# Two-layer transformer encoder with grouped-query attention and a top-two expert layer

A Trainium2 kernel in raw Bass, and a series of changes to it. Each change is traced through the code, then its result is given.

The kernel runs two encoder layers over 256 tokens of width 1024, with one instruction stream per engine and explicit semaphores between them. In each layer the tensor engine transposes x, forms queries, keys and values, and computes attention scores in sixteen duos; the vector engine takes maxima and scales, and the scalar engine does squares, roots and exponentials. The expert layer picks two of sixteen experts per token, gathers up to 64 tokens per expert by matmul, and works through eight pairs of experts, scattering into banks 0 to 3 of `ps`; a flag starts extra rounds when an expert has more than 64 tokens. In the main round, expert weights stream into `ring` and `attw`, even and odd pairs using separate buffers except `ring_w2(1)`, which both share. Counts such as `w1_used` and `w2_used` tell the loading queue when a buffer may be overwritten, and `even_landed`, `odd_landed` and `last_landed` tell the tensor engine when its weights are there.

## The inputs

The reference program's inputs, by name, type and shape:

~~~text
x: float32 [1, 256, 1024]
ln_mix: float32 [2, 1024]
w_qkv: float32 [2, 1024, 1536]
q_norm: float32 [2, 64]
k_norm: float32 [2, 64]
w_o: float32 [2, 1024, 1024]
rel_bias: float32 [16, 32]
sinks: float32 [1, 16]
ln_ffn: float32 [2, 1024]
w_group: float32 [2, 1024, 4]
w_expert: float32 [2, 1024, 16]
w1: float32 [2, 16, 1024, 512]
w3: float32 [2, 16, 1024, 512]
w2: float32 [2, 16, 512, 1024]
~~~

## The kernel

This version passes the check below. Parts that the changes do not touch are left out, as marked.

~~~python
from contextlib import ExitStack
import concourse.bass as bass
import numpy as np
from concourse import mybir
F32 = mybir.dt.float32
I32 = mybir.dt.int32
ALU = mybir.AluOpType
ACT = mybir.ActivationFunctionType
AX = mybir.AxisListType.X
P = 128
D = 1024
SEQ = 256
TT = SEQ // P
KB = D // P
DEPTH = 2
HEADS, KV_HEADS, HD = 16, 4, 64
NQ, NKV = HEADS * HD, KV_HEADS * HD
QKV = NQ + 2 * NKV
SCALE = HD ** -0.5
EPS = 1e-6
NEG = -1e30
WINDOW = 128
BUCKETS = 32
GROUPS, PER_GROUP = 4, 4
EXPERTS = GROUPS * PER_GROUP
DE = 512
FB = DE // P
PAIRS = EXPERTS // 2
SLOTS = 64
ROUNDS = SEQ // SLOTS
UNIT = 4096
LOGITS = GROUPS + EXPERTS
REL = 2 * SEQ
STEPS = 2 * TT
SLICES = 2 * STEPS
DUOS = 2 * SLICES
# ... lines 37 to 60 left out
def encoder(nc, x, ln_mix, w_qkv, q_norm, k_norm, w_o, rel_bias, sinks, ln_ffn, w_group, w_expert,
            w1, w3, w2, table, spread, out):
    with ExitStack() as ctx:
        def sb(name, shape, dt=F32):
            return ctx.enter_context(nc.sbuf_tensor(name, shape, dt))
        def sem(name):
            return ctx.enter_context(nc.semaphore(name))
        x_sb = sb("x_sb", [P, TT, D])
        ring = sb("ring", [P, 6, UNIT])
        attw = sb("attw", [P, 5, UNIT])
        work = sb("work", [P, UNIT])
        TABLE = table.shape[1]
        consts = sb("consts", [P, TABLE])
        ones = sb("ones", [P, P])
        ropet = sb("ropet", [P, 2, 2, TT, HD])
        wr = sb("wr", [P, KB, LOGITS])
        gqk = sb("gqk", [P, DEPTH, 2, HD])
        gains = sb("gains", [P, 2 * DEPTH, KB])
        sink = sb("sink", [P, HEADS])
        stat = sb("stat", [P, 70])
        posm = sb("posm", [P, TT, EXPERTS])
        comb = sb("comb", [P, TT, EXPERTS])
        flag = sb("flag", [P, DEPTH], I32)
        ps = ctx.enter_context(nc.psum_tensor("ps", [P, 8, 512], F32))
        bias_dram = nc.dram_tensor("bias_rows", (HEADS, REL), F32, kind="Internal").ap()
        o = 0
        ident, o = consts[:, o:o + P], o + P
        flip, o = consts[:, o:o + P], o + P
        before, o = consts[:, o:o + P], o + P
# ... lines 90 to 92 left out
        def ring_w13(which, e):
            return ring[:, 2 * which + e, :].rearrange("p (k f) -> p k f", k=KB)
        def ring_w2(e):
            return ring[:, 4 + e, :].rearrange("p (k f) -> p k f", k=FB)
        wqkv = [attw[:, u, :].rearrange("p (k f) -> p k f", k=KB) for u in range(3)]
        wo = attw[:, 3:5, :].rearrange("p u f -> p (u f)").rearrange("p (b f) -> p b f", b=KB)
        def odd_w13(which, e):
            return attw[:, 2 * which + e, :].rearrange("p (k f) -> p k f", k=KB)
        def odd_w2(e):
            return ring_w2(1) if e else attw[:, 4, :].rearrange("p (k f) -> p k f", k=FB)
# ... lines 103 to 146 left out
        squared, ms_ready, root_ready, rstd_ready = sem("squared"), sem("ms_ready"), sem("root_ready"), sem("rstd_ready")
        xt_done, xt_copied = sem("xt_done"), sem("xt_copied")
        qkv_done, sq_done, hms_ready, hroot_ready = sem("qkv_done"), sem("sq_done"), sem("hms_ready"), sem("hroot_ready")
        qkn_ready, turned, turn_copied = sem("qkn_ready"), sem("turned"), sem("turn_copied")
        scored, max_ready, exp_done, p_ready = sem("scored"), sem("max_ready"), sem("exp_done"), sem("p_ready")
        pt_done, pt_copied, pv_done, o_copied = sem("pt_done"), sem("pt_copied"), sem("pv_done"), sem("o_copied")
        wo_done, attn_added = sem("wo_done"), sem("attn_added")
        logits_done, exp_in, exp_out, sel_ready = sem("logits_done"), sem("exp_in"), sem("exp_out"), sem("sel_ready")
        pos_done, routed, flag_ready = sem("pos_done"), sem("routed"), sem("flag_ready")
        moe_out_dve, moe_out_act = sem("moe_out_dve"), sem("moe_out_act")
        dve_step, act_step = sem("dve_step"), sem("act_step")
        class MoeSems:
            def __init__(self, tag, credit):
                self.pg_built = sem(tag + "pg_built")
                self.pc_built = sem(tag + "pc_built")
                self.gathered = sem(tag + "gathered")
                self.xg_copied = sem(tag + "xg_copied")
                self.pc_turned = sem(tag + "pc_turned")
                self.pct_copied = sem(tag + "pct_copied")
# ... lines 166 to 179 left out
        SMALL = 16 * 5
# ... lines 181 to 183 left out
        def more_rounds(eng, L):
            eng.wait_ge(flag_ready, L + 1)
            return eng.value_load(flag[0:1, L:L + 1], min_val=0, max_val=1) > 0
        block = ctx.enter_context(nc.Block())
        @block.sync
        def _(sp):
            def load_wqkv(L, u):
                c = (NQ, 0, 512)[u]
                src = w_qkv[L].rearrange("(k p) f -> p k f", p=P)[:, :, c:c + 512]
                if u == 0:
                    for kh in range(2):
                        sp.dma_start(wqkv[u][:, 4 * kh:4 * kh + 4, :], src[:, 4 * kh:4 * kh + 4, :]).then_inc(wkv_landed[kh], 16)
                else:
                    sp.dma_start(wqkv[u], src).then_inc(wq_landed[u - 1], 16)
            def load_wo(L, a):
                wov = w_o[L].rearrange("(a c j d) f -> c d a j f", a=2, c=2, j=4)
                for c in range(2):
                    sp.dma_start(wo[HD * c:HD * c + HD, 4 * a:4 * a + 4, :], wov[c, :, a]).then_inc(wo_landed, 16)
            def load_unit(L, pair, u, landed, dst=None):
                view = (w1v, w3v, w2v)[u // 2]
                if dst is None:
                    dst = ring_w2(u % 2) if u >= 4 else ring_w13(u // 2, u % 2)
                sp.dma_start(dst, view[L, 2 * pair + u % 2]).then_inc(landed, 16)
            def load_even(L, pair, us):
                for u in us:
                    load_unit(L, pair, u, even_landed[u])
            def load_odd(L, pair, us):
                for u in us:
                    load_unit(L, pair, u, odd_landed[u], odd_w2(0) if u == 4 else odd_w13(u // 2, u % 2))
            def load_over(L, i, load_pair):
                n = PAIRS * L + i + 1
                sp.wait_ge(main.w1_used, n)
                load_pair(L, i + 2, (0, 1))
                sp.wait_ge(main.w3_used, n)
                load_pair(L, i + 2, (2, 3))
                sp.wait_ge(main.w2_used, 2 * n)
                load_unit(L, i + 1, 5, last_landed)
                load_pair(L, i + 2, (4,))
            xv = x.rearrange("b (t p) d -> p (b t) d", p=P)
            sp.dma_start(x_sb[:, 0, :], xv[:, 0, :]).then_inc(x_landed[0], 16)
            sp.dma_start(gain_rows[0:DEPTH * KB, :], ln_mix.rearrange("l (k p) -> (l k) p", p=P)).then_inc(turn_landed, 16)
            sp.dma_start(rel_rows, rel_bias).then_inc(turn_landed, 16)
            sp.dma_start(x_sb[:, 1, :], xv[:, 1, :]).then_inc(x_landed[1], 16)
            load_wqkv(0, 0)
            load_wqkv(0, 1)
            sp.wait_ge(bias_copied, 1)
# ... lines 230 to 233 left out
            load_even(0, 0, range(5))
            load_unit(0, 0, 5, last_landed)
            for L in range(DEPTH):
                n = PAIRS * (L + 1)
                sp.wait_ge(qkv_done, 6 * (L + 1))
                load_odd(L, 1, (2,))
                sp.wait_ge(pv_done, SLICES * (L + 1))
                load_odd(L, 1, (0, 1))
                sp.wait_ge(wo_done, 4 * (L + 1))
                load_odd(L, 1, (3, 4))
                with sp.Fori(0, PAIRS // 2 - 1) as j:
                    load_over(L, 2 * j, load_even)
                    load_over(L, 2 * j + 1, load_odd)
                sp.wait_ge(main.w2_used, 2 * (n - 1))
                load_unit(L, PAIRS - 1, 5, last_landed)
                if L + 1 < DEPTH:
                    sp.wait_ge(main.w1_used, n)
                    load_wqkv(L + 1, 0)
                    load_wqkv(L + 1, 1)
                    sp.wait_ge(main.w3_used, n)
                    load_wqkv(L + 1, 2)
                    load_wo(L + 1, 0)
                    sp.wait_ge(main.w2_used, 2 * n)
                    load_wo(L + 1, 1)
                with sp.If(more_rounds(sp, L)):
                    with sp.Fori(0, ROUNDS - 1) as r:
                        with sp.Fori(0, PAIRS) as i:
                            sp.wait_ge(extra[L].w2_used, r * (2 * PAIRS) + 2 * i + 1)
                            for u in range(6):
                                load_unit(L, i, u, extra_landed[L])
                    sp.wait_ge(extra[L].scattered, (ROUNDS - 1) * PAIRS)
                if L + 1 < DEPTH:
                    load_even(L + 1, 0, range(5))
# ... lines 267 to 276 left out
        def _(pool):
            def load_router(L):
                pool.dma_start(wr[:, :, 0:GROUPS], w_group[L].rearrange("(k p) g -> p k g", p=P)).then_inc(wr_landed, 16)
                pool.dma_start(wr[:, :, GROUPS:LOGITS], w_expert[L].rearrange("(k p) g -> p k g", p=P)).then_inc(wr_landed, 16)
            for L in range(DEPTH):
                for w, g in enumerate((q_norm, k_norm)):
# ... lines 283 to 290 left out
            for u in range(DUOS):
# ... lines 292 to 295 left out
                if u >= 4:
                    pool.wait_ge(max_ready, DUOS + u - 3)
                start = h * REL + P - P * tt
                tile = bass.AP(tensor=bias_dram.tensor, offset=start, ap=[[1, P], [REL, 2], [1, SEQ]])
                pool.dma_start(bias_sb[b], tile).then_inc(bias_landed[b], 16)
        @block.scalar
        def _(act):
# ... lines 303 to 321 left out
            for L in range(DEPTH):
                square_x(2 * L)
                if L == 0:
                    act.wait_ge(bias_made, 1)
                    act.copy(bias_rows, ps[0:HEADS, 3, 0:REL]).then_inc(bias_copied, 1)
                for g in range(6):
                    nh = KV_HEADS if g < 2 else 8
# ... lines 329 to 335 left out
                    act.activation(sq[:, 0:nh * HD], ps[:, g, 0:nh * HD], ACT.Square).then_inc(sq_done, 1)
                    act.wait_ge(hms_ready, 6 * L + g + 1)
                    act.activation(hr[:, 0:nh], hm[:, 0:nh], ACT.Sqrt).then_inc(hroot_ready, 1)
                    if g == 3:
                        act.wait_ge(turned, 5 * L + 1)
                        act.copy(kT.rearrange("p a t -> p (a t)"), ps[:, 6, :]).then_inc(turn_copied, 1)
                    if g == 4:
                        act.wait_ge(turned, 5 * L + 2)
                        act.copy(qT[:, 0, 0].rearrange("p j q -> p (j q)"), ps[:, 7, :]).then_inc(turn_copied, 1)
                for n, (a, tt) in enumerate(((0, 1), (1, 0), (1, 1))):
                    act.wait_ge(turned, 5 * L + 3 + n)
                    act.copy(qT[:, a, tt].rearrange("p j q -> p (j q)"), ps[:, 6 + n % 2, :]).then_inc(turn_copied, 1)
                def copy_probs(u):
                    v, c = divmod(u, 2)
                    act.wait_ge(pt_done, DUOS * L + u + 1)
                    if v >= 2:
                        act.wait_ge(pv_done, SLICES * L + v - 1)
                    act.copy(pT[v % 2][:, c],
                             ps[:, 4 + u % 2, :].rearrange("p (t q) -> p t q", t=TT)).then_inc(pt_copied, 1)
                for u in range(DUOS):
                    act.wait_ge(max_ready, DUOS * L + u + 1)
                    if u >= 4:
                        act.wait_ge(pt_done, DUOS * L + u - 3)
                    for h in range(2):
                        src, scale = (ps[:, u % 4, 256 * h:256 * h + 256], SCALE) if L == 0 else (prob[:, u % 4, h, :], 1.0)
                        last = act.activation(prob[:, u % 4, h, :], src, ACT.Exp, bias=nb[:, u % 2, h:h + 1],
                                              scale=scale, accum_out=sm[:, u % 2, h:h + 1])
                    if L == 1:
                        last = act.activation(se[:, u % 2, :], sd[:, u % 2, :], ACT.Exp)
                    last.then_inc(exp_done, 1)
                    if u >= 2:
                        copy_probs(u - 2)
                copy_probs(DUOS - 2)
                copy_probs(DUOS - 1)
                square_x(2 * L + 1)
                for n in range(2):
                    act.wait_ge(exp_in, 2 * L + n + 1)
                    if n == 0:
                        act.activation(rt[8][:, 0:TT * GROUPS], rt[8][:, 0:TT * GROUPS], ACT.Exp).then_inc(exp_out, 1)
                    else:
                        act.activation(rt[9][:, 0:TT], rt[9][:, 0:TT], ACT.Exp).then_inc(exp_out, 1)
                def moe_pair(m, R, i):
                    n = PAIRS * R + i
                    act.wait_ge(m.w1_used, n + 1)
                    act.activation(h_sb, ps[:, 6, :], ACT.Silu).then_inc(m.silu_done, 1)
                    act.wait_ge(m.ht_done, n + 1)
                    act.copy(hT.rearrange("p k s -> p (k s)"), ps[:, 6, :]).then_inc(m.ht_copied, 1)
                    act.wait_ge(m.pc_turned, n + 1)
                    act.copy(pcT.rearrange("p t c -> p (t c)"), ps[:, 5, 0:TT * P]).then_inc(m.pct_copied, 1)
                    act.wait_ge(m.w2_used, 2 * n + 2 + m.credit)
                    act.copy(y_sb[:, 512:1024], ps[:, 5, :]).then_inc(m.y1_copied, 1)
                with act.Fori(0, PAIRS) as i:
                    moe_pair(main, L, i)
                with act.If(more_rounds(act, L)):
                    with act.Fori(0, ROUNDS - 1) as r:
                        with act.Fori(0, PAIRS) as i:
                            moe_pair(extra[L], r, i)
                    act.wait_ge(extra[L].scattered, (ROUNDS - 1) * PAIRS)
                act.wait_ge(main.scattered, PAIRS * (L + 1))
                for half in range(2):
                    act.copy(x_sb[:, 1, 512 * half:512 * half + 512], ps[:, 2 + half, :]).then_inc(moe_out_act, 1)
        @block.vector
        def _(dve):
            steps = [0]
            def step(ins):
                steps[0] += 1
                ins.then_inc(dve_step, 1)
                dve.wait_ge(dve_step, steps[0])
            dve.memset(ones[:, :], 1.0)
            dve.memset(rel_t[BUCKETS:BUCKETS + 1, :], NEG).then_inc(consts_set, 1)
            dve.wait_ge(gains_turned, 1)
            dve.tensor_copy(gains.rearrange("p n k -> p (n k)"), ps[:, 0, 0:2 * DEPTH * KB]).then_inc(gains_ready, 1)
            dve.tensor_copy(rel_t[0:BUCKETS, :], ps[0:BUCKETS, 0, 64:64 + HEADS]).then_inc(gains_ready, 1)
            dve.wait_ge(gains_ready, 2)
            def make_rotary_tables():
                dve.wait_ge(small_landed, SMALL)
                dve.wait_ge(table_landed, 16)
                for w in range(2):
                    g = gqk[:, 0, w, :].rearrange("p (a f s) -> p a f s", a=2, f=2)
                    for tt in range(TT):
                        for f in range(2):
                            dve.tensor_tensor(ropet[:, w, 0, tt, :].rearrange("p (a f s) -> p a f s", a=2, f=2)[:, :, f, :],
                                              g[:, :, f, :], rope_raw[:, 0, tt], ALU.mult)
                            ins = dve.scalar_tensor_tensor(
                                ropet[:, w, 1, tt, :].rearrange("p (a f s) -> p a f s", a=2, f=2)[:, :, f, :],
                                g[:, :, 1 - f, :], -1.0 if f == 0 else 1.0, rope_raw[:, 1, tt], ALU.mult, ALU.mult)
                ins.then_inc(rope_ready, 1)
                dve.wait_ge(rope_ready, 1)
            def mean_square(n):
                dve.wait_ge(squared, TT * (n + 1))
                dve.tensor_scalar(ms, ssq, 1.0 / D, EPS, ALU.mult, ALU.add).then_inc(ms_ready, 1)
            def inverse_rms(n):
                dve.wait_ge(root_ready, n + 1)
                dve.reciprocal(rstd, root).then_inc(rstd_ready, 1)
                dve.wait_ge(rstd_ready, n + 1)
            def copy_xt(n, only=None):
                for tt in range(TT) if only is None else [only]:
                    for kh in range(2):
                        dve.wait_ge(xt_done, 4 * n + 2 * tt + kh + 1)
                        g = gains[:, n // 2 + DEPTH * (n % 2), 4 * kh:4 * kh + 4].unsqueeze(2).broadcast_to([P, 4, P])
                        dve.tensor_tensor(xT[:, 4 * kh:4 * kh + 4, P * tt:P * tt + P],
                                          ps[:, 4 + 2 * tt + kh, :].rearrange("p (k q) -> p k q", k=4), g,
                                          ALU.mult).then_inc(xt_copied, 1)
            def head_norm(L, g):
                tt, part = g % 2, g // 2
                nh = KV_HEADS if part == 0 else 8
                w = nh * HD
                dve.wait_ge(sq_done, 6 * L + g + 1)
                step(dve.tensor_reduce(hs[:, 0:nh], sq[:, 0:w].rearrange("p (h d) -> p h d", h=nh), AX, ALU.add))
                dve.tensor_scalar(hm[:, 0:nh], hs[:, 0:nh], ms_r2[:, tt:tt + 1], EPS, ALU.mult, ALU.add).then_inc(hms_ready, 1)
                dve.wait_ge(hroot_ready, 6 * L + g + 1)
                step(dve.reciprocal(hrq[:, 0:nh], hr[:, 0:nh]))
                step(dve.tensor_scalar(hs[:, 0:nh], hrq[:, 0:nh], rstd[:, tt:tt + 1], None, ALU.mult))
                heads = lambda ap: ap[:, 0:w].rearrange("p (h d) -> p h d", h=nh)
                step(dve.tensor_tensor(heads(t0), heads(ps[:, g, :]), hs[:, 0:nh].unsqueeze(2).broadcast_to([P, nh, HD]), ALU.mult))
                if part == 0:
                    dve.wait_ge(qkv_done, 6 * L + 2)
                    dve.tensor_scalar(vv[:, tt, :], ps[:, g, 256:512], rstd[:, tt:tt + 1], None, ALU.mult)
                    dst = kn[:, tt, :].rearrange("p (h d) -> p h d", h=nh)
                    shaped = lambda ap: ap[:, 0:w].rearrange("p (h d) -> p h d", h=nh)
                else:
                    slot = 2 * (part - 1) + tt
                    if slot >= 2:
                        dve.wait_ge(turned, 5 * L + slot)
                    dst = qn[:, slot % 2, :].rearrange("p (j c d) -> p c j d", j=4, c=2)
                    shaped = lambda ap: ap[:, 0:w].rearrange("p (c j d) -> p c j d", j=4, c=2)
                which = 0 if part else 1
                if L == 0:
                    C, S = ropet[:, which, 0, tt, :], ropet[:, which, 1, tt, :]
# ... lines 465 to 473 left out
                else:
# ... lines 475 to 480 left out
                    ins.then_inc(qkn_ready, 1)
            def duo_max(L, u):
                bank = ps[:, u % 4, :].rearrange("p (h k) -> p h k", h=2)
                dve.wait_ge(scored, DUOS * L + u + 1)
                if L == 0:
                    step(dve.tensor_reduce(mx[:, u % 2, :], bank, AX, ALU.max))
                    dve.tensor_scalar(nb[:, u % 2, :], mx[:, u % 2, :], -SCALE, None, ALU.mult).then_inc(max_ready, 1)
                    return
                s, b = divmod(u, 4)
                h0 = 8 * (s % 2) + 4 * (b % 2) + 2 * (b // 2)
                dve.wait_ge(bias_landed[b], 16 * (s + 1))
                if u >= 4:
                    dve.wait_ge(pt_done, DUOS * L + u - 3)
                for h in range(2):
                    ins = dve.tensor_tensor_reduce(prob[:, b, h, :], bank[:, h, :], bias_sb[b][:, h, :], SCALE,
                                                   sink[:, h0 + h:h0 + h + 1], ALU.add, ALU.max, mx[:, u % 2, h:h + 1])
                step(ins)
                step(dve.tensor_tensor(sd[:, u % 2, :], sink[:, h0:h0 + 2], mx[:, u % 2, :], ALU.subtract))
                dve.tensor_scalar(nb[:, u % 2, :], mx[:, u % 2, :], -1.0, None, ALU.mult).then_inc(max_ready, 1)
            def duo_scale(L, u):
                dve.wait_ge(exp_done, DUOS * L + u + 1)
                total = sm[:, u % 2, :]
                if L == 1:
                    step(dve.tensor_tensor(rs[:, u % 2, :], total, se[:, u % 2, :], ALU.add))
                    total = rs[:, u % 2, :]
                step(dve.reciprocal(rc[:, u % 2, :], total))
                for h in range(2):
                    ins = dve.tensor_scalar(prob[:, u % 4, h, :], prob[:, u % 4, h, :], rc[:, u % 2, h:h + 1], None, ALU.mult)
                ins.then_inc(p_ready, 1)
                dve.wait_ge(p_ready, DUOS * L + u + 1)
            def copy_o(L, s):
                tt, a = divmod(s, 2)
                dve.wait_ge(pv_done, SLICES * L + 2 * s + 2)
                dve.tensor_copy(oT[:, 4 * a:4 * a + 4, P * tt:P * tt + P],
                                ps[:, 6 + s % 2, :].rearrange("p (j q) -> p j q", j=4)).then_inc(o_copied, 1)
            E = EXPERTS
            by_tile = lambda n, w: rt[n][:, 0:TT * w].rearrange("p (t w) -> p t w", t=TT)
            lg8, top_g, le, off, lm, top_e = (by_tile(0, 8), by_tile(1, 8), by_tile(2, E), by_tile(3, E), by_tile(4, E),
                                              by_tile(5, 8))
            oh1, sel, eg, e12 = by_tile(6, E), by_tile(7, E), by_tile(8, GROUPS), rt[9][:, 0:TT]
            oh2, sum_g, first_w, second_w, oh_sum = by_tile(10, E), rt[11][:, 0:TT], rt[12][:, 0:TT], rt[12][:, 8:8 + TT], rt[13][:, 0:E]
            at_g = top_at[:, 0:8 * TT].rearrange("p (t w) -> p t w", t=TT)
            at_e = top_at[:, 8 * TT:16 * TT].rearrange("p (t w) -> p t w", t=TT)
            def choose(L):
                step(dve.memset(lg8, NEG))
                dve.wait_ge(logits_done, L + 1)
                logit = ps[:, 4, 0:TT * LOGITS].rearrange("p (t w) -> p t w", t=TT)
                dve.tensor_copy(lg8[:, :, 0:GROUPS], logit[:, :, 0:GROUPS])
                step(dve.tensor_copy(le, logit[:, :, GROUPS:LOGITS]))
                for vals, top, at in ((lg8, top_g, at_g), (lm, top_e, at_e)):
                    for tt in range(TT):
                        ins = dve.max(top[:, tt, :], vals[:, tt, :])
                    step(ins)
                    for tt in range(TT):
                        ins = dve.max_index(at[:, tt, :], top[:, tt, :], vals[:, tt, :])
                    step(ins)
                    if vals is lg8:
                        for tt in range(TT):
                            ins = dve.tensor_scalar(off[:, tt, :], group_no, at[:, tt, 0:1], NEG, ALU.not_equal, ALU.mult)
                        step(ins)
                        step(dve.tensor_tensor(lm, le, off, ALU.add))
                for tt in range(TT):
                    ins = dve.tensor_scalar(oh1[:, tt, :], slot_no[:, 0:E], at_e[:, tt, 0:1], None, ALU.is_equal)
                step(ins)
                for tt in range(TT):
                    ins = dve.scalar_tensor_tensor(sel[:, tt, :], slot_no[:, 0:E], at_e[:, tt, 1:2], oh1[:, tt, :],
                                                   ALU.is_equal, ALU.add)
                ins.then_inc(sel_ready, 1)
                dve.wait_ge(sel_ready, L + 1)
# ... lines 550 to 556 left out
            def place(L):
                dve.wait_ge(pos_done, L + 1)
                step(dve.scalar_tensor_tensor(posm[:, :, 0:E], ps[:, 7, 0:TT * E].rearrange("p (t w) -> p t w", t=TT),
                                              1.0, sel, ALU.add, ALU.mult))
                step(dve.tensor_scalar(posm[:, :, 0:E], posm[:, :, 0:E], -1.0, None, ALU.add))
                build_gather(main, 0)
                step(dve.tensor_reduce(oh_sum, ps[:, 7, 2 * E:4 * E].rearrange("p (t w) -> p w t", t=TT), AX, ALU.add))
                step(dve.tensor_reduce(sum_g[:, 0:1], oh_sum, AX, ALU.max))
                dve.tensor_scalar(flag[:, L:L + 1], sum_g[:, 0:1], float(SLOTS), None, ALU.is_gt).then_inc(flag_ready, 1)
                dve.wait_ge(flag_ready, L + 1)
            def weigh_choice(L):
                dve.wait_ge(exp_out, 2 * L + 2)
                dve.tensor_scalar(second_w, e12, 1.0, None, ALU.add)
                step(dve.tensor_reduce(sum_g, eg, AX, ALU.add))
                step(dve.tensor_tensor(sum_g, sum_g, second_w, ALU.mult))
                step(dve.reciprocal(first_w, sum_g))
                step(dve.tensor_tensor(second_w, first_w, e12, ALU.mult))
                dve.tensor_tensor(oh1, oh1, first_w.unsqueeze(2).broadcast_to([P, TT, E]), ALU.mult)
                step(dve.tensor_tensor(oh2, oh2, second_w.unsqueeze(2).broadcast_to([P, TT, E]), ALU.mult))
                step(dve.tensor_tensor(comb[:, :, :], oh1[:, :, :], oh2[:, :, :], ALU.add))
            def column(t, tt, n):
                return t[:, tt, n:n + 1] if isinstance(n, int) else t[:, tt, bass.ds(n, 1)]
            def build_gather(m, pair):
                for tt in range(TT):
                    for e in range(2):
                        ins = dve.tensor_scalar(pg[:, tt, e, :], slot_no, column(posm, tt, 2 * pair + e), rstd[:, tt:tt + 1],
                                                ALU.is_equal, ALU.mult)
                ins.then_inc(m.pg_built, 1)
# ... lines 585 to 590 left out
            def copy_gathered(L, m, n, half):
                dve.wait_ge(m.gathered, 2 * n + half + 1)
                g = gains[:, L + DEPTH, 4 * half:4 * half + 4].unsqueeze(2).broadcast_to([P, 4, P])
                dve.tensor_tensor(xg[:, 4 * half:4 * half + 4, :], ps[:, 7 - half, :].rearrange("p (k s) -> p k s", k=4), g,
                                  ALU.mult).then_inc(m.xg_copied, 1)
            def moe_pair(L, m, R, i, last=False):
                n = PAIRS * R + i
                if not last:
                    dve.wait_ge(m.gathered, 2 * n + 2)
                    build_gather(m, i + 1)
                build_combine(m, i)
                dve.wait_ge(m.silu_done, n + 1)
                dve.wait_ge(m.w3_used, n + 1)
                dve.tensor_tensor(h_sb, h_sb, ps[:, 7, :], ALU.mult).then_inc(m.h_ready, 1)
                if not last:
                    copy_gathered(L, m, n + 1, 0)
                dve.wait_ge(m.w2_used, 2 * n + 1 + m.credit)
                dve.tensor_copy(y_sb[:, 0:512], ps[:, 4, :]).then_inc(m.y0_copied, 1)
                if not last:
                    copy_gathered(L, m, n + 1, 1)
            def moe_round(L, m, R):
                for half in range(2):
                    copy_gathered(L, m, PAIRS * R, half)
                with dve.Fori(0, PAIRS - 1) as i:
                    moe_pair(L, m, R, i)
                moe_pair(L, m, R, PAIRS - 1, last=True)
            for L in range(DEPTH):
                mean_square(2 * L)
                copy_xt(2 * L)
                inverse_rms(2 * L)
                step(dve.scalar_tensor_tensor(ms_r2, rstd, 1.0 / HD, rstd, ALU.mult, ALU.mult))
                if L == 0:
                    make_rotary_tables()
                for g in range(6):
                    head_norm(L, g)
                for u in range(DUOS):
                    duo_max(L, u)
                    if u:
                        duo_scale(L, u - 1)
                    if u >= 8 and u % 4 == 0:
                        copy_o(L, u // 4 - 2)
                duo_scale(L, DUOS - 1)
                copy_o(L, STEPS - 2)
                copy_o(L, STEPS - 1)
                for n in range(4):
                    tt, half = divmod(n, 2)
                    dve.wait_ge(wo_done, 4 * L + n + 1)
                    xs = x_sb[:, tt, 512 * half:512 * half + 512]
                    dve.tensor_tensor(xs, xs, ps[:, n, :], ALU.add).then_inc(attn_added, 1)
                    if n == 3:
                        copy_xt(2 * L + 1, 0)
                mean_square(2 * L + 1)
                copy_xt(2 * L + 1, 1)
                choose(L)
                inverse_rms(2 * L + 1)
                weigh_choice_in(L)
                place(L)
                weigh_choice(L)
                moe_round(L, main, L)
                dve.wait_ge(main.scattered, PAIRS * (L + 1))
                with dve.If(more_rounds(dve, L)):
                    m = extra[L]
                    with dve.Fori(0, ROUNDS - 1) as r:
                        dve.tensor_scalar(posm[:, :, :], posm[:, :, :], -float(SLOTS), None, ALU.add).then_inc(m.pg_built, 1)
                        dve.wait_ge(m.pg_built, (PAIRS + 1) * r + 1)
                        build_gather(m, 0)
                        moe_round(L, m, r)
                        dve.wait_ge(m.scattered, PAIRS * r + PAIRS)
                for half in range(2):
                    dve.tensor_copy(x_sb[:, 0, 512 * half:512 * half + 512], ps[:, half, :]).then_inc(moe_out_dve, 1)
        @block.tensor
        def _(pe):
            def turn_x(n, only=None):
                for tt in range(TT) if only is None else [only]:
                    if n == 0:
                        pe.wait_ge(x_landed[tt], 16)
                    elif n % 2:
                        pe.wait_ge(attn_added, 4 * (n // 2) + 2 * tt + 2)
# ... lines 669 to 682 left out
            for L in range(DEPTH):
                order = ident if L == 0 else flip
                turn_x(2 * L)
                if L == 0:
                    pe.wait_ge(gains_ready, 2)
                    pe.wait_ge(consts_set, 1)
                    pe.wait_ge(spread_landed, 16)
                    pe.matmul(ps[0:HEADS, 3, 0:REL], rel_t, spread_sb, start=True, stop=True).then_inc(bias_made, 1)
                for g in range(6):
                    part, tt = divmod(g, 2)
# ... lines 693 to 705 left out
                    if g == 3:
                        pe.wait_ge(xt_copied, 8 * L + 4)
                        pe.wait_ge(qkn_ready, 6 * L + 2)
                        for a in range(2):
                            for t in range(TT):
                                last = pe.transpose(ps[:, 6, 256 * a + P * t:256 * a + P * t + P],
                                                    kn[:, t, P * a:P * a + P], ident)
                        last.then_inc(turned, 1)
                    if g == 4:
                        pe.wait_ge(qkn_ready, 6 * L + 3)
                        for j in range(4):
                            last = pe.transpose(ps[:, 7, P * j:P * j + P], qn[:, 0, P * j:P * j + P], order)
                        last.then_inc(turned, 1)
                def turn_q(n):
                    pe.wait_ge(qkn_ready, 6 * L + 3 + n)
                    pe.wait_ge(turn_copied, 5 * L + n)
                    for j in range(4):
                        last = pe.transpose(ps[:, 7 - n % 2, P * j:P * j + P], qn[:, n % 2, P * j:P * j + P], order)
                    last.then_inc(turned, 1)
                def scores(v):
                    tt, a, jj = v // 4, v // 2 % 2, v % 2
                    if v < 2:
                        pe.wait_ge(turn_copied, 5 * L + 2)
                        pe.wait_ge(qkn_ready, 6 * L + 2 + 2 * v)
                    else:
                        pe.wait_ge(exp_done if L == 0 else max_ready, DUOS * L + 2 * v - 2)
                    if v == 2:
                        pe.wait_ge(turn_copied, 5 * L + 5)
                    for h in range(2):
                        for c in range(2):
# ... lines 736 to 741 left out
                def turn_probs(u):
                    pe.wait_ge(p_ready, DUOS * L + u + 1)
                    if u >= 2:
                        pe.wait_ge(pt_copied, DUOS * L + u - 1)
                    for t in range(TT):
                        for h in range(2):
                            q0 = 256 * t + P * h
                            last = pe.transpose(ps[:, 4 + u % 2, q0:q0 + P], prob[:, u % 4, h, P * t:P * t + P], order)
                    last.then_inc(pt_done, 1)
                def weigh(v):
                    s, jj = divmod(v, 2)
                    a = s % 2
                    pe.wait_ge(pt_copied, DUOS * L + 2 * v + 2)
                    if s >= 2:
                        pe.wait_ge(o_copied, STEPS * L + s - 1)
# ... lines 757 to 781 left out
                pe.wait_ge(wo_landed, 64 * (L + 1))
                pe.wait_ge(exp_done if L == 0 else max_ready, DUOS * (L + 1))
                pe.wait_ge(o_copied, STEPS * L + 2)
                project(0)
# ... lines 786 to 793 left out
                def seed(tt):
                    for half in range(2):
                        pe.matmul(ps[:, 2 * tt + half, :], ident, x_sb[:, tt, 512 * half:512 * half + 512], start=True, stop=True)
# ... lines 797 to 807 left out
                E = EXPERTS
                sel_row = sel.rearrange("p t w -> p (t w)")
                pe.matmul(ps[:, 7, 0:2 * E], before, sel_row, start=True, stop=False)
                pe.matmul(ps[:, 7, E:2 * E], ones[:, :], sel[:, 0, :], start=False, stop=True)
                pe.matmul(ps[:, 7, 2 * E:4 * E], ones[:, :], sel_row, start=True, stop=True).then_inc(pos_done, 1)
                def gather(m, half):
                    for k in range(4):
                        c = (4 * half + k) * P
                        for tt in range(TT):
                            last = pe.matmul(ps[:, 7 - half, P * k:P * k + P], x_sb[:, tt, c:c + P],
                                             pg[:, tt].rearrange("p e s -> p (e s)"), start=(tt == 0), stop=(tt == TT - 1))
                    last.then_inc(m.gathered, 1)
                def scatter(m, n):
                    pe.wait_ge(m.y0_copied, n)
                    pe.wait_ge(m.y1_copied, n)
                    for tt in range(TT):
                        for half in range(2):
                            last = pe.matmul(ps[:, 2 * tt + half, :], pcT[:, tt, :], y_sb[:, 512 * half:512 * half + 512],
                                             start=False, stop=False, skip_group_check=True)
                    last.then_inc(m.scattered, 1)
                def moe_pair(m, R, i, built, landed, w13=ring_w13, w2=ring_w2, first=False, last_pair=False):
                    n = PAIRS * R + i
                    pe.wait_ge(m.xg_copied, 2 * n + 2)
                    for which, used in ((0, m.w1_used), (1, m.w3_used)):
                        landed(2 * which)
                        landed(2 * which + 1)
                        for k in range(KB):
                            for e in range(2):
                                last = pe.matmul(ps[SLOTS * e:SLOTS * e + SLOTS, 6 + which, :],
                                                 xg[:, k, SLOTS * e:SLOTS * e + SLOTS], w13(which, e)[:, k, :],
                                                 start=(k == 0), stop=(k == KB - 1), tile_position=(0, SLOTS * e))
                        last.then_inc(used, 1)
                    if not first:
                        scatter(m, n)
                    pe.wait_ge(m.h_ready, n + 1)
                    for k in range(FB):
                        last = pe.transpose(ps[:, 6, P * k:P * k + P], h_sb[:, P * k:P * k + P], ident)
                    last.then_inc(m.ht_done, 1)
                    if not last_pair:
                        pe.wait_ge(m.pg_built, built + 1)
                        gather(m, 0)
                    pe.wait_ge(m.pc_built, n + 1)
                    for tt in range(TT):
                        last = pe.transpose(ps[:, 5, P * tt:P * tt + P], pc[:, tt].rearrange("p e s -> p (e s)"), ident)
                    last.then_inc(m.pc_turned, 1)
                    pe.wait_ge(m.ht_copied, n + 1)
                    landed(4)
                    landed(5)
                    for half in range(2):
                        for k in range(FB):
                            for e in range(2):
                                last = pe.matmul(ps[SLOTS * e:SLOTS * e + SLOTS, 4 + half, :],
                                                 hT[:, k, SLOTS * e:SLOTS * e + SLOTS],
                                                 w2(e)[:, k, 512 * half:512 * half + 512],
                                                 start=(k == 0), stop=(k == FB - 1), tile_position=(0, SLOTS * e))
                        last.then_inc(m.w2_used, 1)
                        if half == 0:
                            if not last_pair:
                                gather(m, 1)
                            pe.wait_ge(m.pct_copied, n + 1)
                pe.wait_ge(main.pg_built, PAIRS * L + 1)
                pe.wait_ge(flag_ready, L + 1)
                gather(main, 0)
                gather(main, 1)
                b0 = PAIRS * L
                def even_has(i, half_i):
                    return lambda u: pe.wait_ge(*((even_landed[u], 16 * half_i + 16 * (PAIRS // 2 * L + 1)) if u < 5 else
                                                  (last_landed, 16 * i + 16 * (b0 + 1))))
                def odd_has(i, half_i):
                    return lambda u: pe.wait_ge(*((odd_landed[u], 16 * half_i + 16 * (PAIRS // 2 * L + 1)) if u < 5 else
                                                  (last_landed, 16 * i + 16 * (b0 + 1))))
                moe_pair(main, L, 0, b0 + 1, even_has(0, 0), first=True)
                with pe.Fori(0, PAIRS // 2 - 1) as j:
                    moe_pair(main, L, 2 * j + 1, 2 * j + (b0 + 2), odd_has(2 * j + 1, j), odd_w13, odd_w2)
                    moe_pair(main, L, 2 * j + 2, 2 * j + (b0 + 3), even_has(2 * j + 2, j + 1))
                moe_pair(main, L, PAIRS - 1, b0 + PAIRS, odd_has(PAIRS - 1, PAIRS // 2 - 1), odd_w13, odd_w2, last_pair=True)
                scatter(main, PAIRS * (L + 1))
                with pe.If(more_rounds(pe, L)):
                    m = extra[L]
                    pe.transpose(ps[:, 7, 0:P], ident, ident).then_inc(m.w2_used, 1)
                    with pe.Fori(0, ROUNDS - 1) as r:
                        has = lambda i: (lambda u: pe.wait_ge(extra_landed[L], 96 * PAIRS * r + 96 * i + 96))
                        b0 = (PAIRS + 1) * r + 1
                        pe.wait_ge(m.pg_built, b0 + 1)
                        gather(m, 0)
                        gather(m, 1)
# ... lines 894 to 898 left out
_INS = ["x", "ln_mix", "w_qkv", "q_norm", "k_norm", "w_o", "rel_bias", "sinks", "ln_ffn", "w_group", "w_expert",
        "w1", "w3", "w2"]
def kernel(**inputs):
# ... lines 902 to 906 left out
    for name, a in [(n, np.ascontiguousarray(inputs[n])) for n in _INS] + [("table", table), ("spread", spread)]:
        arrays[f"in_{name}_dram"] = a
        args.append(nc.dram_tensor(f"in_{name}_dram", a.shape, mybir.dt.from_np(a.dtype), kind="ExternalInput").ap())
    out = nc.dram_tensor("out_dram", (1, SEQ, D), F32, kind="ExternalOutput").ap()
# ... lines 911 to 914 left out
~~~

## The check

Each version is built for the chip and then run in the instruction-level simulator with its race detector on. The run must end, and the outputs must be finite and agree with the reference within bounds. A version can fail by a data race (a PSUM bank conflict among them), a semaphore race, a deadlock, NaN or inf, wrong values, a read of memory that it has not written, or a refusal by the build. The simulator fills memory that was never written with NaN and refuses most reads of bytes that still belong to an earlier tile.

## Change 1, to the kernel above

~~~diff
--- before.py
+++ after.py
@@ -210,14 +210,17 @@
             def load_odd(L, pair, us):
                 for u in us:
                     load_unit(L, pair, u, odd_landed[u], odd_w2(0) if u == 4 else odd_w13(u // 2, u % 2))
-            def load_over(L, i, load_pair):
+            def load_over(L, i, load_pair, mine, others, done, others_done):
                 n = PAIRS * L + i + 1
                 sp.wait_ge(main.w1_used, n)
-                load_pair(L, i + 2, (0, 1))
+                load_pair(L, i + 2, (0,))
+                sp.wait_ge(others[4], others_done)
+                load_pair(L, i + 2, (1,))
                 sp.wait_ge(main.w3_used, n)
-                load_pair(L, i + 2, (2, 3))
+                load_pair(L, i + 2, (2,))
+                sp.wait_ge(mine[1], done)
+                load_pair(L, i + 2, (3,))
                 sp.wait_ge(main.w2_used, 2 * n)
-                load_unit(L, i + 1, 5, last_landed)
                 load_pair(L, i + 2, (4,))
             xv = x.rearrange("b (t p) d -> p (b t) d", p=P)
             sp.dma_start(x_sb[:, 0, :], xv[:, 0, :]).then_inc(x_landed[0], 16)
@@ -242,10 +245,9 @@
                 sp.wait_ge(wo_done, 4 * (L + 1))
                 load_odd(L, 1, (3, 4))
                 with sp.Fori(0, PAIRS // 2 - 1) as j:
-                    load_over(L, 2 * j, load_even)
-                    load_over(L, 2 * j + 1, load_odd)
-                sp.wait_ge(main.w2_used, 2 * (n - 1))
-                load_unit(L, PAIRS - 1, 5, last_landed)
+                    k = 16 * j + 16 * (PAIRS // 2 * L + 1)
+                    load_over(L, 2 * j, load_even, even_landed, odd_landed, k + 16, k)
+                    load_over(L, 2 * j + 1, load_odd, odd_landed, even_landed, k + 16, k + 16)
                 if L + 1 < DEPTH:
                     sp.wait_ge(main.w1_used, n)
                     load_wqkv(L + 1, 0)
@@ -374,7 +376,7 @@
                         act.activation(rt[8][:, 0:TT * GROUPS], rt[8][:, 0:TT * GROUPS], ACT.Exp).then_inc(exp_out, 1)
                     else:
                         act.activation(rt[9][:, 0:TT], rt[9][:, 0:TT], ACT.Exp).then_inc(exp_out, 1)
-                def moe_pair(m, R, i):
+                def moe_pair(m, R, i, load_last=False):
                     n = PAIRS * R + i
                     act.wait_ge(m.w1_used, n + 1)
                     act.activation(h_sb, ps[:, 6, :], ACT.Silu).then_inc(m.silu_done, 1)
@@ -383,9 +385,12 @@
                     act.wait_ge(m.pc_turned, n + 1)
                     act.copy(pcT.rearrange("p t c -> p (t c)"), ps[:, 5, 0:TT * P]).then_inc(m.pct_copied, 1)
                     act.wait_ge(m.w2_used, 2 * n + 2 + m.credit)
+                    if load_last:
+                        act.dma_start(ring_w2(1), w2v[L, 2 * i + 3]).then_inc(last_landed, 16)
                     act.copy(y_sb[:, 512:1024], ps[:, 5, :]).then_inc(m.y1_copied, 1)
-                with act.Fori(0, PAIRS) as i:
-                    moe_pair(main, L, i)
+                with act.Fori(0, PAIRS - 1) as i:
+                    moe_pair(main, L, i, load_last=True)
+                moe_pair(main, L, PAIRS - 1)
                 with act.If(more_rounds(act, L)):
                     with act.Fori(0, ROUNDS - 1) as r:
                         with act.Fori(0, PAIRS) as i:
~~~

The change moves the loads of `ring_w2(1)` for every pair of the main round but each layer's first from the sync queue to the scalar queue, and adds waits between the other unit loads in `load_over`. Two things are to be checked: whether `ring_w2(1)` is free and `last_landed` counts the right pair at each scalar load, and whether the counts awaited on `others[4]` and `mine[1]` name loads already issued.

Every pair, even or odd, reads `ring_w2(1)` in its `w2(e)` matmuls. `main.w2_used` rises once per half, so 2n + 2 with n = 8L + i marks the end of pair i's second half. The Trainium skill, "TensorE: Matmul & The Clock Gate", states that matmuls complete in program order, so the slot's reads are over when `act.dma_start(ring_w2(1), w2v[L, 2 * i + 3])` is issued. It fetches expert 2(i + 1) + 1, for i = 0 to 6. Pair i awaits `last_landed` at 16(8L + i + 1) before it can raise that `w2_used`, so the next load starts from a full count and its 16 belongs to pair i + 1.

In the even call `others[4]` is `odd_landed[4]` at k = 16(4L + j + 1), pair 2j + 1: issued by `load_odd(L, 1, (3, 4))` for j = 0, otherwise by the previous trip's last line. In the odd call it is `even_landed[4]` at k + 16, pair 2j + 2, issued as the even call ended. `mine[1]` at k + 16 names the load of `(1,)` in the same call. Every awaited load is already issued.

Verdict: it passes the check.

Result: the version passed the check.

## Change 2, on top of change 1

This one passes the check and is taken as given; later changes start from it.

~~~diff
--- before.py
+++ after.py
@@ -77,7 +77,7 @@
         gqk = sb("gqk", [P, DEPTH, 2, HD])
         gains = sb("gains", [P, 2 * DEPTH, KB])
         sink = sb("sink", [P, HEADS])
-        stat = sb("stat", [P, 70])
+        stat = sb("stat", [P, 71])
         posm = sb("posm", [P, TT, EXPERTS])
         comb = sb("comb", [P, TT, EXPERTS])
         flag = sb("flag", [P, DEPTH], I32)
@@ -153,6 +153,7 @@
         wo_done, attn_added = sem("wo_done"), sem("attn_added")
         logits_done, exp_in, exp_out, sel_ready = sem("logits_done"), sem("exp_in"), sem("exp_out"), sem("sel_ready")
         pos_done, routed, flag_ready = sem("pos_done"), sem("routed"), sem("flag_ready")
+        tile_summed = sem("tile_summed")
         moe_out_dve, moe_out_act = sem("moe_out_dve"), sem("moe_out_act")
         dve_step, act_step = sem("dve_step"), sem("act_step")
         class MoeSems:
@@ -453,6 +454,8 @@
                 step(dve.tensor_scalar(hs[:, 0:nh], hrq[:, 0:nh], rstd[:, tt:tt + 1], None, ALU.mult))
                 heads = lambda ap: ap[:, 0:w].rearrange("p (h d) -> p h d", h=nh)
                 step(dve.tensor_tensor(heads(t0), heads(ps[:, g, :]), hs[:, 0:nh].unsqueeze(2).broadcast_to([P, nh, HD]), ALU.mult))
+                if g == 5:
+                    duo_max(L, 0)
                 if part == 0:
                     dve.wait_ge(qkv_done, 6 * L + 2)
                     dve.tensor_scalar(vv[:, tt, :], ps[:, g, 256:512], rstd[:, tt:tt + 1], None, ALU.mult)
@@ -620,18 +623,18 @@
                     moe_pair(L, m, R, i)
                 moe_pair(L, m, R, PAIRS - 1, last=True)
             for L in range(DEPTH):
+                copy_xt(2 * L, 0)
                 mean_square(2 * L)
-                copy_xt(2 * L)
+                copy_xt(2 * L, 1)
                 inverse_rms(2 * L)
                 step(dve.scalar_tensor_tensor(ms_r2, rstd, 1.0 / HD, rstd, ALU.mult, ALU.mult))
                 if L == 0:
                     make_rotary_tables()
                 for g in range(6):
                     head_norm(L, g)
-                for u in range(DUOS):
+                for u in range(1, DUOS):
                     duo_max(L, u)
-                    if u:
-                        duo_scale(L, u - 1)
+                    duo_scale(L, u - 1)
                     if u >= 8 and u % 4 == 0:
                         copy_o(L, u // 4 - 2)
                 duo_scale(L, DUOS - 1)
@@ -652,15 +655,16 @@
                 place(L)
                 weigh_choice(L)
                 moe_round(L, main, L)
-                dve.wait_ge(main.scattered, PAIRS * (L + 1))
                 with dve.If(more_rounds(dve, L)):
                     m = extra[L]
+                    dve.wait_ge(main.scattered, PAIRS * (L + 1))
                     with dve.Fori(0, ROUNDS - 1) as r:
                         dve.tensor_scalar(posm[:, :, :], posm[:, :, :], -float(SLOTS), None, ALU.add).then_inc(m.pg_built, 1)
                         dve.wait_ge(m.pg_built, (PAIRS + 1) * r + 1)
                         build_gather(m, 0)
                         moe_round(L, m, r)
                         dve.wait_ge(m.scattered, PAIRS * r + PAIRS)
+                dve.wait_ge(tile_summed, L + 1)
                 for half in range(2):
                     dve.tensor_copy(x_sb[:, 0, 512 * half:512 * half + 512], ps[:, half, :]).then_inc(moe_out_dve, 1)
         @block.tensor
@@ -822,13 +826,15 @@
                             last = pe.matmul(ps[:, 7 - half, P * k:P * k + P], x_sb[:, tt, c:c + P],
                                              pg[:, tt].rearrange("p e s -> p (e s)"), start=(tt == 0), stop=(tt == TT - 1))
                     last.then_inc(m.gathered, 1)
-                def scatter(m, n):
+                def scatter(m, n, final=False):
                     pe.wait_ge(m.y0_copied, n)
                     pe.wait_ge(m.y1_copied, n)
                     for tt in range(TT):
                         for half in range(2):
                             last = pe.matmul(ps[:, 2 * tt + half, :], pcT[:, tt, :], y_sb[:, 512 * half:512 * half + 512],
                                              start=False, stop=False, skip_group_check=True)
+                        if final and tt == 0:
+                            last.then_inc(tile_summed, 1)
                     last.then_inc(m.scattered, 1)
                 def moe_pair(m, R, i, built, landed, w13=ring_w13, w2=ring_w2, first=False, last_pair=False):
                     n = PAIRS * R + i
@@ -886,7 +892,7 @@
                     moe_pair(main, L, 2 * j + 1, 2 * j + (b0 + 2), odd_has(2 * j + 1, j), odd_w13, odd_w2)
                     moe_pair(main, L, 2 * j + 2, 2 * j + (b0 + 3), even_has(2 * j + 2, j + 1))
                 moe_pair(main, L, PAIRS - 1, b0 + PAIRS, odd_has(PAIRS - 1, PAIRS // 2 - 1), odd_w13, odd_w2, last_pair=True)
-                scatter(main, PAIRS * (L + 1))
+                scatter(main, PAIRS * (L + 1), final=True)
                 with pe.If(more_rounds(pe, L)):
                     m = extra[L]
                     pe.transpose(ps[:, 7, 0:P], ident, ident).then_inc(m.w2_used, 1)
~~~

## Change 3, on top of change 2

~~~diff
--- before.py
+++ after.py
@@ -345,9 +345,14 @@
                     if g == 4:
                         act.wait_ge(turned, 5 * L + 2)
                         act.copy(qT[:, 0, 0].rearrange("p j q -> p (j q)"), ps[:, 7, :]).then_inc(turn_copied, 1)
-                for n, (a, tt) in enumerate(((0, 1), (1, 0), (1, 1))):
-                    act.wait_ge(turned, 5 * L + 3 + n)
-                    act.copy(qT[:, a, tt].rearrange("p j q -> p (j q)"), ps[:, 6 + n % 2, :]).then_inc(turn_copied, 1)
+                act.wait_ge(consts_set, 1)
+                act.activation(stat[:, 70:71], ones[:, 0:1], ACT.Exp)
+                def copy_q(n):
+                    a, tt = divmod(n, 2)
+                    act.wait_ge(turned, 5 * L + 2 + n)
+                    act.copy(qT[:, a, tt].rearrange("p j q -> p (j q)"), ps[:, 7 - n % 2, :]).then_inc(turn_copied, 1)
+                copy_q(1)
+                copy_q(2)
                 def copy_probs(u):
                     v, c = divmod(u, 2)
                     act.wait_ge(pt_done, DUOS * L + u + 1)
@@ -366,6 +371,8 @@
                     if L == 1:
                         last = act.activation(se[:, u % 2, :], sd[:, u % 2, :], ACT.Exp)
                     last.then_inc(exp_done, 1)
+                    if u == 0:
+                        copy_q(3)
                     if u >= 2:
                         copy_probs(u - 2)
                 copy_probs(DUOS - 2)
~~~

The change adds a one-column `Exp` from `ones` into `stat[:, 70:71]` before the remaining query copies, and moves the last of them, `copy_q(3)`, behind the first duo's exponentials. Two things are to be checked: whether `consts_set` guarantees that `ones` is written before that `Exp` reads it, and whether the first `max_ready` can arrive without the `turn_copied` increment of `copy_q(3)`.

`dve.memset(ones[:, :], 1.0)` opens the vector stream, and `consts_set` is attached to the next memset, of `rel_t[BUCKETS:BUCKETS + 1, :]`. The first output starts at partition 0, the second at row 32, another quadrant. The Trainium skill, "VectorE: DVE Perf Modes", states that such an instruction starts only when every earlier Vector instruction has finished, so count 1 implies that `ones` is written. The result goes to column 70, past the 70 columns that the kernel's own views of `stat` can use.

`duo_max(L, 0)` awaits the first `scored`, and `scores(0)` asks for `turn_copied` 5L + 2. `copy_q(1)`, `copy_q(2)` and `copy_q(3)` make counts 3, 4 and 5; `turn_q(n)` asks for 5L + 3 at most, and in the printed lines 5L + 5 is asked for only at `v == 2`. So the first `max_ready` arrives without the fifth. `copy_q(3)` needs `turn_q(3)`, which awaits `qkn_ready` 6L + 6 and the copy by `copy_q(1)`. The version it starts from awaited that transpose before any duo's `Exp`, so nothing ahead of it on the unchanged tensor queue hangs on `exp_done`. No circle forms.

Verdict: it passes the check.

Result: the version passed the check.

## Change 4, on top of change 2

~~~diff
--- before.py
+++ after.py
@@ -345,9 +345,13 @@
                     if g == 4:
                         act.wait_ge(turned, 5 * L + 2)
                         act.copy(qT[:, 0, 0].rearrange("p j q -> p (j q)"), ps[:, 7, :]).then_inc(turn_copied, 1)
-                for n, (a, tt) in enumerate(((0, 1), (1, 0), (1, 1))):
-                    act.wait_ge(turned, 5 * L + 3 + n)
-                    act.copy(qT[:, a, tt].rearrange("p j q -> p (j q)"), ps[:, 6 + n % 2, :]).then_inc(turn_copied, 1)
+                act.activation(stat[:, 70:71], stat[:, 70:71], ACT.Exp, scale=0.0)
+                def copy_q(n):
+                    a, tt = divmod(n, 2)
+                    act.wait_ge(turned, 5 * L + 2 + n)
+                    act.copy(qT[:, a, tt].rearrange("p j q -> p (j q)"), ps[:, 7 - n % 2, :]).then_inc(turn_copied, 1)
+                copy_q(1)
+                copy_q(2)
                 def copy_probs(u):
                     v, c = divmod(u, 2)
                     act.wait_ge(pt_done, DUOS * L + u + 1)
@@ -366,6 +370,8 @@
                     if L == 1:
                         last = act.activation(se[:, u % 2, :], sd[:, u % 2, :], ACT.Exp)
                     last.then_inc(exp_done, 1)
+                    if u == 0:
+                        copy_q(3)
                     if u >= 2:
                         copy_probs(u - 2)
                 copy_probs(DUOS - 2)
~~~

The change adds a one-column `Exp` with scale 0.0 that reads and writes `stat[:, 70:71]`, and moves the last query copy, `copy_q(3)`, behind the first duo's exponentials. Two things are to be checked: whether the first `max_ready` can arrive without the `turn_copied` increment of `copy_q(3)`, and whether `stat[:, 70:71]` has been written by the time that `Exp` first reads it.

`scores(0)` asks for `turn_copied` 5L + 2, which the copies of `kT` and `qT[:, 0, 0]` supply. `copy_q(3)` makes the fifth count, and in the printed lines 5L + 5 is awaited only at `v == 2`; `turn_q(n)` asks for 5L + 3 at most. `duo_max(L, 0)` awaits `scored`, so the first `max_ready` can arrive before `copy_q(3)`, and this place holds.

The kernel above declares `stat = sb("stat", [P, 70])`, so none of its views reaches past column 69. The version it starts from widens it to `[P, 71]` and adds no line that names column 70. The only instruction that touches it is `act.activation(stat[:, 70:71], stat[:, 70:71], ACT.Exp, scale=0.0)`, whose input is read before its output is written. In layer 0, after the loop over g, nothing has filled that column.

The scale of 0.0 does not spare the read: the Trainium skill, "ScalarE: Activation LUTs", gives `func(scale * in + bias)`, with the input still an operand. No other line reads column 70, so a chip's output would not be harmed, but the check forbids reading memory never written, and the version stops at this first `Exp`.

Verdict: it reads memory that it has not written, or goes out of bounds.

Result: the version read memory that it had not written, or went out of bounds.

~~~text
RuntimeError: Attempt to read data for sbuf tensor stat (id: 17) accessed memory that's uninitialized
~~~
